# A change to a kernel

A Trainium2 kernel in Tile. Each change is traced through the code before it is run; then its result is given, and at the end why.

## The inputs

From the reference program:

~~~python
D_MODEL = 1024
BATCH = 1
SEQ = 256
DEPTH = 2
DEC_BATCH = 1
DEC_SEQ = 256
PAST_LEN = 128
N_MIXERS = 2
N_ATTN_LAYERS = (DEPTH + 1) // 2
N_CONV_LAYERS = DEPTH // 2
ATTN_HEAD_DIM = 128
ATTN_HEADS = D_MODEL // ATTN_HEAD_DIM
WINDOWS = (128, 512, 2048)
DILATIONS = (1, 4, 16)
N_GROUPS = len(WINDOWS)
QKV_COLS = N_GROUPS * 3 * ATTN_HEADS * ATTN_HEAD_DIM
ROPE_THETA = 500000.0
ROT_DIM = ATTN_HEAD_DIM // 4
NEG_INF = -1e30
CONV_WIDTH = 3
PEER_HEADS = 8
PEER_N_KEYS = 128
PEER_N_EXPERTS = PEER_N_KEYS * PEER_N_KEYS
PEER_QUERY_DIM = 256
PEER_HALF = PEER_QUERY_DIM // 2
PEER_TOPK = 16
PEER_CHUNK = 128
PLE_DIM = 256
DEEPNORM_ALPHA = (2.0 * DEPTH) ** 0.25
DEEPNORM_BETA = (8.0 * DEPTH) ** -0.25
LN_EPS = 1e-5
kernel_name = "hybrid_dilated_attn_shortconv_peer_encoder"
_drawn_inputs = setup_inputs
def setup_inputs(seed: int = 0) -> dict:
    key = jax.random.key(seed)
    ks = jax.random.split(key, 20)
    f32 = jnp.float32
    D = D_MODEL
    nrm = lambda k, shape, scale: jax.random.normal(k, shape, f32) * scale
    return {
        "x_prompt": nrm(ks[0], (BATCH, SEQ, D), 1.0),
        "x_sample": nrm(ks[1], (DEC_BATCH, DEC_SEQ, D), 1.0),
        "p_prompt": nrm(ks[2], (DEPTH, BATCH, SEQ, PLE_DIM), 1.0),
        "p_sample": nrm(ks[3], (DEPTH, DEC_BATCH, DEC_SEQ, PLE_DIM), 1.0),
        "attn_w_qkv": nrm(ks[4], (N_ATTN_LAYERS, D, QKV_COLS), D ** -0.5),
        "attn_w_out": nrm(ks[5], (N_ATTN_LAYERS, ATTN_HEADS * ATTN_HEAD_DIM, D), DEEPNORM_BETA * (ATTN_HEADS * ATTN_HEAD_DIM) ** -0.5),
        "conv_w_in": nrm(ks[6], (N_CONV_LAYERS, D, 3 * D), D ** -0.5),
        "conv_kernel": nrm(ks[7], (N_CONV_LAYERS, CONV_WIDTH, D), CONV_WIDTH ** -0.5),
        "conv_w_out": nrm(ks[8], (N_CONV_LAYERS, D, D), DEEPNORM_BETA * D ** -0.5),
        "peer_w_query": nrm(ks[9], (DEPTH, D, PEER_HEADS * PEER_QUERY_DIM), D ** -0.5),
        "peer_sub_keys": nrm(ks[10], (DEPTH, PEER_HEADS, 2, PEER_N_KEYS, PEER_HALF), PEER_HALF ** -0.5),
        "peer_u": nrm(ks[11], (DEPTH, PEER_N_EXPERTS, D), D ** -0.5),
        "peer_v": nrm(ks[12], (DEPTH, PEER_N_EXPERTS, D), DEEPNORM_BETA * PEER_HEADS ** -0.5),
        "ln1_gain": 1.0 + nrm(ks[13], (DEPTH, D), 0.01),
        "ln1_bias": nrm(ks[14], (DEPTH, D), 0.01),
        "ln2_gain": 1.0 + nrm(ks[15], (DEPTH, D), 0.01),
        "ln2_bias": nrm(ks[16], (DEPTH, D), 0.01),
        "ple_w_proj": nrm(ks[17], (DEPTH, PLE_DIM, D), PLE_DIM ** -0.5),
        "ple_w_gate": nrm(ks[18], (DEPTH, D, D), D ** -0.5),
    }
def setup_inputs(seed=0):
    import zlib
    import numpy as np
    out = dict(_drawn_inputs(seed))
    spreads = {}
    factors = {'ln1_gain': 3.403, 'ln1_bias': 3.407, 'ln2_gain': 3.801, 'ln2_bias': 4.009}
    for name, (base, spread) in spreads.items():
        noise = np.random.default_rng([zlib.crc32(name.encode()), seed]).standard_normal(out[name].shape)
        drawn = base * np.exp(spread * noise) if base else spread * noise
        out[name] = __import__('jax').numpy.asarray(drawn.astype(out[name].dtype))
    for name, factor in factors.items():
        out[name] = (out[name] * factor).astype(out[name].dtype)
    return out
~~~

## The kernel

This version passes the check below.

~~~python
import math
from contextlib import ExitStack
import concourse.bass as bass
import concourse.tile as tile
from concourse import mybir
from concourse._compat import with_exitstack
F32 = mybir.dt.float32
F8 = mybir.dt.float8e4
F16 = mybir.dt.float16
I32 = mybir.dt.int32
U32 = mybir.dt.uint32
AF = mybir.ActivationFunctionType
ALU = mybir.AluOpType
AX = mybir.AxisListType
P = 128
D = 1024
S = 256
NT = S // P
KC = D // P
H = 8
HD = 128
NG = 3
RH = 16
PH = 8
NK = 128
TOPK = 16
NSEL = PH * TOPK
ALPHA = 4.0 ** 0.25
EPS = 1e-5
SCALE = 1.0 / math.sqrt(HD)
RECTS = ((0, 1, 16), (1, 1, 8), (2, 2, 5), (4, 4, 3), (8, 8, 1))
NC_ = sum(na * n for _, na, n in RECTS)
WB = 1024
DEPTH = 2
CH = 16
TG = 16
GSC = 32768.0
ONE8 = 0x42600000
GB = 8
UR = 5
@with_exitstack
def encoder_trunk(ctx: ExitStack, tc: tile.TileContext, A: dict):
    nc = tc.nc
    ep = ctx.enter_context
    PS = bass.MemoryType.PSUM
    cp = ep(tc.tile_pool(name="const", bufs=1))
    stp = ep(tc.tile_pool(name="state", bufs=1))
    gp = ep(tc.tile_pool(name="gather", bufs=GB))
    kp = ep(tc.tile_pool(name="k2", bufs=6))
    pav = ep(tc.tile_pool(name="pav", bufs=2, space=PS))
    drp = ep(tc.tile_pool(name="drp", bufs=2, space=bass.MemoryType.DRAM))
    sp = ep(tc.tile_pool(name="small", bufs=2))
    n_ = [0]
    def T(pool, shape, tag, dt=F32, bufs=None):
        n_[0] += 1
        kw = {} if bufs is None else {"bufs": bufs}
        return pool.tile(shape, dt, name=f"{tag}_{n_[0]}", tag=tag, **kw)
    def k2(shape, pool=None):
        n = 1
        for v in shape:
            n *= v
        t = T(pool or kp, [P, 512], "k2")[:, :n]
        if len(shape) == 2:
            t = t.rearrange("p (a b) -> p a b", b=shape[1])
        return t
    ident = T(cp, [P, P], "ident")
    nc.scalar.dma_start(ident, A["ident"])
    iota = T(cp, [P, NC_], "iota")
    iota16 = T(cp, [P, CH, 2 * TG], "iota16", F16)
    iotaj = T(cp, [P, NK // 4], "iotaj", F16)
    def load_iotas():
        nc.scalar.dma_start(iota, A["iota"].broadcast_to([P, NC_]))
        nc.scalar.dma_start(iota16.rearrange("p a b -> p (a b)"), A["iota16"].broadcast_to([P, CH * 2 * TG]))
        nc.scalar.dma_start(iotaj, A["iotaj"].broadcast_to([P, NK // 4]))
    class Env:
        pass
    def wload(e, src, n=WB):
        raw = e.raw()[:, :n]
        nc.sync.dma_start(raw, src)
        return raw
    def mm(out, a, b, first, last):
        nc.tensor.matmul(out, a, b, start=first, stop=last)
    def wblocks(e, name, nb, cols=512):
        kpb = WB // cols
        src = A[name]
        for b in range(src.shape[1]):
            w = wload(e, src[nb, b])
            yield b * kpb, kpb, w.rearrange("p (c n) -> p c n", n=cols)
    def token_major_steps(e, xt, name, nb, ps, kcs=KC):
        ps += [e.mm() for _ in range(NT)]
        for c0, n, w in wblocks(e, name, nb):
            for t in range(NT):
                for c in range(n):
                    kc = c0 + c
                    mm(ps[t], xt[:, kc, t * P:(t + 1) * P], w[:, c], kc == 0, kc == kcs - 1)
            yield 2.5
    def token_major(e, xt, name, nb, kcs=KC):
        ps = []
        for _ in token_major_steps(e, xt, name, nb, ps, kcs):
            pass
        return ps
    def col_major(e, xt, name, cb):
        ps = e.mm()[:, :S]
        for c0, n, w in wblocks(e, name, cb, cols=P):
            for kc in range(KC):
                mm(ps, w[:, kc], xt[:, kc], kc == 0, kc == KC - 1)
        return ps
    def transpose_x(e, x, xt, natural=False):
        for t in range(NT):
            for half in range(2):
                pt = e.tr([4, P])
                for j in range(4):
                    kc = half * 4 + j
                    nc.tensor.transpose(pt[:, j], x[t][:, kc * P:(kc + 1) * P], ident)
                if not natural:
                    nc.scalar.activation(xt[:, half * 4:half * 4 + 4, t * P:(t + 1) * P], pt, AF.Copy)
                else:
                    for j in range(4):
                        o = xt[:, half * 4 + j].rearrange("p (q a b) -> p b a q", q=16, a=4, b=4)[:, 2 * t:2 * t + 2]
                        nc.scalar.activation(o, pt[:, j].rearrange("p (b a q) -> p b a q", b=2, a=4, q=16), AF.Copy)
        return xt
    def ln_params(e, which, i):
        g, b = e.ln(), e.ln()
        nc.scalar.dma_start(g, A[f"{which}_gain"][i:i + 1, :].broadcast_to([P, D]))
        nc.scalar.dma_start(b, A[f"{which}_bias"][i:i + 1, :].broadcast_to([P, D]))
        return g, b
    def layer_norm(xs, g, b):
        n = len(xs)
        mv = T(sp, [P, NT, 2], "lnmv")[:, :n]
        for t in range(n):
            st = T(sp, [P, 2, 6], "lnst")
            for c in range(2):
                nc.vector.bn_stats(st[:, c], xs[t][:, c * 512:(c + 1) * 512])
            nc.vector.bn_aggr(mv[:, t], st)
        ve, sd, r, a = (T(sp, [P, NT], f"ln{k}")[:, :n] for k in "vsra")
        nc.scalar.activation(ve, mv[:, :, 1], AF.Copy, bias=EPS)
        nc.scalar.activation(sd, ve, AF.Sqrt)
        nc.vector.reciprocal(r, sd)
        for t in range(n):
            q, v, w = (z[:, t:t + 1] for z in (r, ve, a))
            nc.scalar.activation(w, q, AF.Copy, scale=q)
            nc.scalar.activation(w, w, AF.Copy, scale=v)
            nc.scalar.activation(w, w, AF.Copy, scale=-0.5, bias=1.5)
            nc.scalar.activation(q, q, AF.Copy, scale=w)
        for t in range(n):
            x = xs[t]
            nc.vector.scalar_tensor_tensor(x, x, mv[:, t, 0:1], g, op0=ALU.subtract, op1=ALU.mult)
            nc.vector.scalar_tensor_tensor(x, x, r[:, t:t + 1], b, op0=ALU.mult, op1=ALU.add)
    def out_proj(e, x, ops, name, early=None):
        for nb in range(2):
            if nb == 0 and early:
                ps, steps = early
                for _ in steps:
                    pass
            else:
                ps = token_major(e, ops, name, nb)
            for t in range(NT):
                o = x[t][:, nb * 512:(nb + 1) * 512]
                nc.vector.scalar_tensor_tensor(o, o, ALPHA, ps[t], op0=ALU.mult, op1=ALU.add)
    def attention(e, g, x):
        ap = e.attn
        xt = e.xt()
        first = e.mask is None
        for kb in range(0, KC, 2):
            nc.scalar.dma_start(xt[:, kb:kb + 2].rearrange("p c s -> p (c s)"), A[f"xT{g}"][:, kb * S:(kb + 2) * S])
        if first:
            e.mask = T(ap, [P, NT, 512], "mask", bufs=1)
            e.rope = T(ap, [P, NT, 2, 2 * RH], "rope", bufs=1)
            nc.scalar.dma_start(e.rope, A["rope"])
        mask, rope = e.mask, e.rope
        ot = e.xt()
        done = {}
        def project(hp):
            base = (hp // 2) * 9 + (0 if hp % 2 == 0 else 5)
            qkT = T(ap, [P, NG, 4, S], "qkT", bufs=2)
            for gr in range(NG):
                ps = token_major(e, xt, "w_qkv", base + gr)
                for t in range(NT):
                    st = e.k2([4, HD])
                    nc.scalar.activation(st, ps[t].rearrange("p (a d) -> p a d", d=HD), AF.Copy)
                    c = rope[:, t, 0].unsqueeze(1).to_broadcast([P, 4, 2 * RH])
                    m1 = T(ap, [P, 4, 2 * RH], "rm1", bufs=2)
                    m2 = T(ap, [P, 4, 2 * RH], "rm2", bufs=2)
                    nc.gpsimd.tensor_tensor(m1, st[:, :, :2 * RH], c, op=ALU.mult)
                    for hf in range(2):
                        sn = rope[:, t, 1, hf * RH:(hf + 1) * RH].unsqueeze(1).to_broadcast([P, 4, RH])
                        nc.gpsimd.tensor_tensor(m2[:, :, hf * RH:(hf + 1) * RH], st[:, :, (1 - hf) * RH:(2 - hf) * RH], sn, op=ALU.mult)
                    nc.gpsimd.tensor_tensor(st[:, :, :2 * RH], m1, m2, op=ALU.add)
                    pt = e.tr([4, P])
                    for j in range(4):
                        nc.tensor.transpose(pt[:, j], st[:, j], ident)
                    nc.scalar.activation(qkT[:, gr, :, t * P:(t + 1) * P], pt, AF.Copy)
                yield 11
            v01 = T(ap, [P, NT, 2, 2, HD], "v01", bufs=2)
            ps = token_major(e, xt, "w_qkv", base + 3)
            for t in range(NT):
                nc.scalar.activation(v01[:, t].rearrange("p a b d -> p (a b d)"), ps[t], AF.Copy)
            yield 11
            if hp % 2 == 0:
                v2 = T(ap, [P, NT, 4, HD], "v2", bufs=2)
                ps = token_major(e, xt, "w_qkv", base + 4)
                for t in range(NT):
                    nc.scalar.activation(v2[:, t].rearrange("p a d -> p (a d)"), ps[t], AF.Copy)
                yield 11
            else:
                v2 = done[hp - 1][2]
            done[hp] = qkT, v01, v2
        def attend(hp):
            qkT, v01, v2 = done[hp]
            def scores(hh, t):
                sl = slice(t * P, (t + 1) * P)
                sc = e.sc([512])
                nc.tensor.matmul(sc[:, 0:256], qkT[:, 0, hh, sl], qkT[:, 0, 2 + hh], start=True, stop=True)
                nc.tensor.matmul(sc[:, 256:384], qkT[:, 1, hh, sl], qkT[:, 1, 2 + hh, sl], start=True, stop=True)
                nc.tensor.matmul(sc[:, 384:512], qkT[:, 2, hh, sl], qkT[:, 2, 2 + hh, sl], start=True, stop=True)
                pr = e.k2([4, P])
                prf = pr.rearrange("p a b -> p (a b)")
                nc.vector.scalar_tensor_tensor(prf, sc, SCALE, mask[:, t], op0=ALU.mult, op1=ALU.add)
                nm = T(sp, [P, 1], "nm")
                nc.vector.tensor_reduce(nm, prf, axis=AX.X, op=ALU.max, negate=True)
                den = T(sp, [P, 1], "den")
                nc.scalar.activation(prf, prf, AF.Exp, bias=nm, accum_out=den)
                rd = T(sp, [P, 1], "rd")
                nc.vector.reciprocal(rd, den)
                nc.scalar.activation(prf, prf, AF.Copy, scale=rd)
                return pr
            def values(hh, t, pr):
                h = hp * 2 + hh
                sl = slice(t * P, (t + 1) * P)
                pt = e.tr([4, P])
                for j in range(4):
                    nc.tensor.transpose(pt[:, j], pr[:, j], ident)
                pT = e.k2([4, P])
                nc.scalar.activation(pT, pt, AF.Copy)
                ov = e.sc([512])
                vs = (v01[:, 0, 0, hh], v01[:, 1, 0, hh], v01[:, t, 1, hh], v2[:, t, (hp % 2) * 2 + hh])
                for j in range(4):
                    nc.tensor.matmul(ov[:, :P], vs[j], pT[:, j], start=j == 0, stop=j == 3)
                nc.scalar.activation(ot[:, h, sl], ov[:, :P], AF.Copy)
            held = []
            for hh in range(2):
                for t in range(NT):
                    held.append((hh, t, scores(hh, t)))
                    if len(held) > AHEAD:
                        values(*held.pop(0))
                    yield 2.5
            for z in held:
                values(*z)
        yield from project(0)
        if first:
            nc.scalar.dma_start(mask, A["mask"])
            load_iotas()
        for t in range(NT):
            nc.scalar.dma_start(x[t], A[f"x{g}"][t])
        for hp in range(H // 2):
            if hp + 1 < H // 2:
                nxt = project(hp + 1)
                for cost in attend(hp):
                    yield cost
                    yield next(nxt, 0.0)
                yield from nxt
            else:
                ps = []
                steps = token_major_steps(e, ot, "w_out", 0, ps)
                for u, cost in enumerate(attend(hp)):
                    yield cost
                    if u < EARLY:
                        yield next(steps)
        out_proj(e, x, ot, "w_out", (ps, steps))
        yield 22
    def conv(e, x):
        xt = transpose_x(e, x, e.xt2(), natural=True)
        bounce = e.bounce
        if bounce:
            hd = T(drp, [P, KC, S], "hd")
        else:
            ht = e.xt()
        ck = T(sp, [P, KC, 3], "ck", bufs=1)
        nc.scalar.dma_start(ck, A["convk"])
        nat = lambda z: z.rearrange("p (q a b) -> p b a q", q=16, a=4, b=4)
        po = lambda z: z.rearrange("p (b a q) -> p b a q", q=16, a=4, b=4)
        for m in range(KC):
            ps = col_major(e, xt, "c_in", 3 * m)
            gc = k2([S])
            nc.scalar.activation(gc, ps, AF.Copy)
            ps = col_major(e, xt, "c_in", 3 * m + 1)
            hb = k2([S + 2])
            nc.gpsimd.memset(hb[:, 0:1], 0.0)
            nc.gpsimd.memset(hb[:, S + 1:S + 2], 0.0)
            nc.vector.tensor_mul(hb[:, 1:S + 1], gc, ps)
            cv = k2([S])
            nc.scalar.activation(cv, hb[:, 0:S], AF.Copy, scale=ck[:, m, 0:1])
            nc.vector.scalar_tensor_tensor(cv, hb[:, 1:S + 1], ck[:, m, 1:2], cv, op0=ALU.mult, op1=ALU.add)
            nc.vector.scalar_tensor_tensor(cv, hb[:, 2:S + 2], ck[:, m, 2:3], cv, op0=ALU.mult, op1=ALU.add)
            ps = col_major(e, xt, "c_in", 3 * m + 2)
            if bounce:
                hv = k2([S])
                nc.vector.tensor_mul(po(hv), nat(cv), nat(ps))
                nc.scalar.dma_start(hd[:, m], hv)
            else:
                nc.vector.tensor_mul(cv, cv, ps)
                nc.scalar.activation(po(ht[:, m]), nat(cv), AF.Copy)
            yield 10
        if bounce:
            ht = e.xt()
            for kb in range(0, KC, 4):
                nc.sync.dma_start(ht[:, kb:kb + 4], hd[:, kb:kb + 4])
        out_proj(e, x, ht, "c_out")
        yield 28
    def route(e, i, xt, need_t):
        kb = f"{int(need_t)}"
        eis = [[T(sp, [P, 2 * TOPK], f"ei{kb}{t}{nb}", I32, bufs=1) for nb in range(4)] for t in range(NT)] if not need_t else None
        efs = [T(sp, [P, NSEL], f"ef{kb}{t}", bufs=1) for t in range(NT)]
        gts = [T(sp, [P, PH, TOPK], f"gate{kb}{t}", bufs=1) for t in range(NT)]
        for nb in range(4):
            keys = k2([4, NK])
            nc.scalar.dma_start(keys, A[f"keys{i}"][nb])
            qT = [k2([2, S]) for _ in range(2)]
            for j in range(4):
                nc.scalar.activation(qT[j // 2][:, j % 2], col_major(e, xt, f"w_q{i}", 4 * nb + j), AF.Copy)
            for t in range(NT):
                pk = e.sc([4, NK])
                for j in range(4):
                    nc.tensor.matmul(pk[:, j], qT[j // 2][:, j % 2, t * P:(t + 1) * P], keys[:, j], start=True, stop=True)
                sc = k2([4, NK])
                nc.scalar.activation(sc, pk, AF.Copy)
                sv = T(sp, [P, 2, 2, TOPK], "sv")
                si = T(sp, [P, 2, 2, TOPK], "si", U32)
                for j in range(4):
                    s, v, x = sc[:, j], sv[:, j // 2, j % 2], si[:, j // 2, j % 2]
                    nc.vector.max(v[:, 0:8], s)
                    nc.vector.max_index(x[:, 0:8], v[:, 0:8], s)
                    nc.vector.match_replace(s, v[:, 0:8], s, -3.0e38)
                    nc.vector.max(v[:, 8:16], s)
                    nc.vector.max_index(x[:, 8:16], v[:, 8:16], s)
                sif = T(sp, [P, 2, 2, TOPK], "sif", bufs=SB)
                nc.scalar.activation(sif[:, :, 0], si[:, :, 0], AF.Copy, scale=float(NK))
                nc.scalar.activation(sif[:, :, 1], si[:, :, 1], AF.Copy)
                cand = T(sp, [P, 2, NC_], "cand")
                ci = T(sp, [P, 2, NC_], "ci", bufs=SB)
                for dst, src, eng in ((cand, sv, nc.vector), (ci, sif, nc.gpsimd)):
                    off = 0
                    for a0, na, n in RECTS:
                        for h in range(2) if na > 1 and n > 1 else (slice(0, 2),):
                            if na > 1 and n > 1:
                                eng.tensor_tensor(dst[:, h, off:off + na * n].rearrange("p (a b) -> p a b", b=n),
                                                  src[:, h, 1, 0:n].unsqueeze(1).to_broadcast([P, na, n]),
                                                  src[:, h, 0, a0:a0 + na].unsqueeze(2).to_broadcast([P, na, n]), op=ALU.add)
                            elif n > 1:
                                eng.tensor_tensor(dst[:, :, off:off + n], src[:, :, 1, 0:n], src[:, :, 0, a0:a0 + 1].to_broadcast([P, 2, n]), op=ALU.add)
                            else:
                                eng.tensor_tensor(dst[:, :, off:off + na], src[:, :, 0, a0:a0 + na], src[:, :, 1, 0:1].to_broadcast([P, 2, na]), op=ALU.add)
                        off += na * n
                fv = T(sp, [P, 2, TOPK], "fv")
                fi = T(sp, [P, 2, TOPK], "fi", U32)
                for h in range(2):
                    c = cand[:, h]
                    nc.vector.max(fv[:, h, 0:8], c)
                    nc.vector.max_index(fi[:, h, 0:8], fv[:, h, 0:8], c)
                    nc.vector.match_replace(c, fv[:, h, 0:8], c, -3.0e38)
                    nc.vector.max(fv[:, h, 8:16], c)
                    nc.vector.max_index(fi[:, h, 8:16], fv[:, h, 8:16], c)
                fif = T(sp, [P, 2, TOPK], "fif")
                nc.scalar.activation(fif, fi, AF.Copy)
                ef = efs[t][:, nb * 32:(nb + 1) * 32]
                for h in range(2):
                    for k in range(TOPK):
                        junk = T(sp, [P, NC_], "junk", bufs=2)
                        lk = nc.gpsimd if k >= LKP else nc.vector
                        lk.scalar_tensor_tensor(junk, iota, fif[:, h, k:k + 1], ci[:, h], op0=ALU.is_equal, op1=ALU.mult,
                                                       accum_out=ef[:, h * TOPK + k:h * TOPK + k + 1])
                if not need_t:
                    nc.vector.tensor_copy(eis[t][nb], ef)
                gt = gts[t][:, 2 * nb:2 * nb + 2]
                nf = T(sp, [P, 2], "nf")
                gs = T(sp, [P, 2], "gsum")
                nc.scalar.activation(nf, fv[:, :, 0], AF.Copy, scale=-1.0)
                for h in range(2):
                    nc.scalar.activation(gt[:, h], fv[:, h], AF.Exp, bias=nf[:, h:h + 1], accum_out=gs[:, h:h + 1])
                nc.vector.reciprocal(gs, gs)
                for h in range(2):
                    nc.scalar.activation(gt[:, h], gt[:, h], AF.Copy, scale=gs[:, h:h + 1])
                yield RCOST
        if not need_t:
            return eis, gts
        iT = T(stp, [P, NT, P], "iT", F16)
        jT = T(stp, [P, NT, P], "jT", F16)
        vT = T(stp, [P, NT, P], "vT")
        gT = T(stp, [P, 2, NT, P], "gT", F16)
        for t in range(NT):
            pk = k2([4, NSEL])
            ij = [pk[:, k].bitcast(I32) for k in range(3)]
            nc.vector.tensor_copy(ij[2], efs[t])
            nc.vector.tensor_scalar(ij[0], ij[2], 7, None, op0=ALU.logical_shift_right)
            nc.vector.tensor_scalar(ij[1], ij[2], 2, NK // 4 - 1, op0=ALU.logical_shift_right, op1=ALU.bitwise_and)
            nc.vector.tensor_scalar(ij[2], ij[2], 3, 26, op0=ALU.bitwise_and, op1=ALU.logical_shift_left)
            nc.vector.tensor_scalar(ij[2], ij[2], ONE8, None, op0=ALU.bitwise_or)
            pt = e.tr([4, P])
            for k in range(2):
                f = pk[:, 3] if k == 0 else efs[t]
                nc.vector.tensor_copy(f, ij[k])
                nc.tensor.transpose(pt[:, k], f, ident)
            nc.tensor.transpose(pt[:, 2], pk[:, 2], ident)
            nc.tensor.transpose(pt[:, 3], gts[t].rearrange("p a b -> p (a b)"), ident)
            nc.vector.tensor_copy(iT[:, t], pt[:, 0])
            nc.vector.tensor_copy(jT[:, t], pt[:, 1])
            nc.scalar.activation(vT[:, t], pt[:, 2], AF.Copy)
            nc.scalar.activation(gT[:, 0, t], pt[:, 3], AF.Copy, scale=GSC)
            nc.vector.scalar_tensor_tensor(gT[:, 1, t], pt[:, 3], GSC, gT[:, 0, t], op0=ALU.mult, op1=ALU.subtract)
        return [z.rearrange("p t c -> p (t c)") for z in (iT, jT, vT)] + [gT.rearrange("p q t c -> p q (t c)")]
    def gather(tab, idx):
        t = T(gp, [P, D], "g")
        nc.gpsimd.indirect_dma_start(out=t, out_offset=None, in_=tab, in_offset=bass.IndirectOffsetOnAxis(ap=idx, axis=0))
        return t
    def peer_gather(i, x, sel, done):
        u, v = A[f"u{i}"], A[f"v{i}"]
        eis, gts = sel
        def index(t, c):
            return eis[t][c // 32][:, c % 32:c % 32 + 1]
        def up(t, h):
            dots = T(sp, [P, TOPK], "dots", bufs=2)
            for k in range(TOPK):
                r = gather(u, index(t, h * TOPK + k))
                nc.vector.scalar_tensor_tensor(r, r, 1.0, x[t], op0=ALU.mult, op1=ALU.mult, accum_out=dots[:, k:k + 1])
                if k % 4 == 3:
                    yield GCOST
            cf = T(sp, [P, TOPK], "cf", bufs=2)
            nc.scalar.activation(cf, dots, AF.Gelu)
            nc.vector.tensor_mul(cf, cf, gts[t][:, h])
            cfs[t, h] = cf
        def down(t, h):
            cf = cfs.pop((t, h))
            if h == 0:
                acc[t] = T(stp, [P, D], "acc")
            for k in range(TOPK):
                r = gather(v, index(t, h * TOPK + k))
                c = cf[:, k:k + 1]
                if h == 0 and k == 0:
                    nc.vector.tensor_scalar(acc[t], r, c, None, op0=ALU.mult)
                else:
                    nc.vector.scalar_tensor_tensor(acc[t], r, c, acc[t], op0=ALU.mult, op1=ALU.add)
                if k % 4 == 3:
                    yield GCOST
            if h == PH - 1:
                nc.vector.scalar_tensor_tensor(x[t], x[t], ALPHA, acc[t], op0=ALU.mult, op1=ALU.add)
                done(t)
        cfs, acc = {}, {}
        yield 0.0
        steps = [(t, h) for t in range(NT) for h in range(PH)]
        yield from up(*steps[0])
        for n, step in enumerate(steps):
            if n + 1 < len(steps):
                yield from up(*steps[n + 1])
            yield from down(*step)
    def dense_u(e, i, xt, hid, b0):
        for b in range(2):
            w = wload(e, A[f"uT{i}"][b0 + b]).rearrange("p (c n) -> p c n", n=P)
            for kc in range(KC):
                mm(hid[:, b], w[:, kc], xt[:, kc], kc == 0, kc == KC - 1)
    def dense_pre(e, i, xt, pre):
        for p in range(NPRE):
            if p % 4 == 0:
                store = T(e.xp, [P, 4, 2, S], "x")
            hid = T(e.pout, [P, 512], "out").rearrange("p (a b) -> p a b", b=S)
            dense_u(e, i, xt, hid, 2 * p)
            nc.scalar.activation(store[:, p % 4], hid, AF.Gelu)
            pre.append(store[:, p % 4])
            yield 0.0
    def peer_dense(e, i, xt, sel, spill, newx, pre):
        dp = e.dense
        iT, jT, vT, gT = sel
        out = [[T(e.pout, [P, 512], "out") for _ in range(2)] for _ in range(NT)]
        nblk = NK
        pend = None
        def down(hid, G, pr, b0):
            if hid is None:
                hs = pre[b0 // 2]
            else:
                hs = T(dp, [P, 2, S], "hs", bufs=2)
                nc.scalar.activation(hs, hid, AF.Gelu)
            nc.vector.scalar_tensor_tensor(hs, hs, 1.0 / GSC, G[:, 2 * pr:2 * pr + 2], op0=ALU.mult, op1=ALU.mult)
            for b in range(2):
                blk = b0 + b
                w = wload(e, A[f"v{i}"][blk * P:(blk + 1) * P, :])
                for t in range(NT):
                    for n in range(2):
                        mm(out[t][n], hs[:, b, t * P:(t + 1) * P], w[:, n * 512:(n + 1) * 512], blk == 0, blk == nblk - 1)
        Jw = T(dp, [P, S, NK // 4], "J", I32, bufs=1)
        for tg in range(S // TG // 2):
            ts = slice(tg * 2 * TG, (tg + 1) * 2 * TG)
            bc = [P, 2 * TG, NK // 4]
            eq = T(dp, [P, 2 * CH * 2 * TG], "I0", F16, bufs=2).rearrange("p (a b) -> p a b", b=NK // 4)
            nc.vector.tensor_tensor(eq, iotaj.unsqueeze(1).to_broadcast(bc), jT[:, ts].unsqueeze(2).to_broadcast(bc), op=ALU.is_equal)
            nc.vector.tensor_tensor(Jw[:, ts], eq, vT[:, ts].unsqueeze(2).to_broadcast(bc), op=ALU.mult)
        J = Jw.rearrange("p a b -> p (a b)").bitcast(F8).rearrange("p (a b) -> p a b", b=NK)
        yield 30
        def scatter(c):
            G = T(dp, [P, CH, S], "G", bufs=2)
            ic = T(dp, [P, S], "ic", F16, bufs=1)
            nc.vector.tensor_scalar(ic, iT, float(-c * CH), None, op0=ALU.add)
            for tg in range(S // TG):
                ts = slice(tg * TG, (tg + 1) * TG)
                if tg % 2 == 0:
                    t2 = slice(tg * TG, (tg + 2) * TG)
                    I1 = T(dp, [P, CH, 2 * TG], "I1", F16, bufs=1)
                    I0w = T(dp, [P, 2 * CH * 2 * TG], "I0", F16, bufs=2).rearrange("p (q a b) -> p q a b", q=2, a=CH)
                    nc.vector.tensor_tensor(I1, iota16, ic[:, t2].unsqueeze(1).to_broadcast([P, CH, 2 * TG]), op=ALU.is_equal)
                    bc = [P, 2, CH, 2 * TG]
                    nc.vector.tensor_tensor(I0w, I1.unsqueeze(1).to_broadcast(bc), gT[:, :, t2].unsqueeze(2).to_broadcast(bc), op=ALU.mult)
                I0 = I0w[:, :, :, (tg % 2) * TG:(tg % 2 + 1) * TG]
                ps = T(e.phid, [P, 512], "hid").rearrange("p (a q b) -> p a q b", q=2, b=CH)
                gv = G[:, :, ts]
                if c < SCU:
                    for k in range(TG):
                        for q in range(2):
                            nc.tensor.matmul(ps[:, k, 0], J[:, tg * TG + k], I0[:, q, :, k], start=q == 0, stop=q == 1)
                    nc.scalar.activation(gv, ps[:, :, 0].rearrange("p a b -> p b a"), AF.Copy)
                    yield G
                    continue
                for k in range(TG):
                    nc.tensor.matmul(ps[:, k], J[:, tg * TG + k], I0[:, :, :, k], start=True, stop=True)
                nc.scalar.activation(gv, ps[:, :, 0].rearrange("p a b -> p b a"), AF.Copy)
                nc.vector.tensor_tensor(gv, gv, ps[:, :, 1].rearrange("p a b -> p b a"), op=ALU.add)
                yield G
        G = None
        for G in scatter(0):
            pass
        yield 15
        for c in range(nblk // CH):
            nxt = scatter(c + 1) if c + 1 < nblk // CH else iter(())
            Gn = None
            for pr in range(CH // 2):
                b0 = c * CH + 2 * pr
                if len(pre) > b0 // 2:
                    hid = None
                else:
                    hid = T(e.phid, [P, 512], "hid").rearrange("p (a b) -> p a b", b=S)
                    dense_u(e, i, xt, hid, b0)
                if pend:
                    down(*pend)
                pend = (hid, G, pr, b0)
                Gn = next(nxt, Gn)
                Gn = next(nxt, Gn)
                yield 13
            G = Gn
        down(*pend)
        x = newx()
        for t in range(NT):
            nc.sync.dma_start(x[t], spill[t])
            for n in range(2):
                o = x[t][:, n * 512:(n + 1) * 512]
                nc.vector.scalar_tensor_tensor(o, o, ALPHA, out[t][n], op0=ALU.mult, op1=ALU.add)
        return x
    def ple(e, g, i, x, which):
        pt = e.pt()
        nc.sync.dma_start(pt, A[f"pT{g}"][i].rearrange("p (c s) -> p c s", s=S))
        project = lambda nb: token_major(e, pt, f"w_p{i}", nb, kcs=2)
        pp = project(0) if e.deep else None
        if which:
            norms(e, which, i, x)
        xt = transpose_x(e, x, e.xt())
        for nb in range(2):
            if nb:
                pp = project(nb) if e.deep else None
            ps = token_major(e, xt, f"w_g{i}", nb)
            sg = []
            for t in range(NT):
                s = k2([512])
                nc.scalar.activation(s, ps[t], AF.Sigmoid)
                sg.append(s)
            pp = pp or project(nb)
            for t in range(NT):
                o = x[t][:, nb * 512:(nb + 1) * 512]
                nc.vector.tensor_mul(sg[t], sg[t], pp[t])
                nc.vector.tensor_add(o, o, sg[t])
                if i == DEPTH - 1:
                    nc.sync.dma_start(A[f"out{g}"][t][:, nb * 512:(nb + 1) * 512], o)
            yield 15
    def norms(e, which, i, x):
        gb = ln_params(e, which, i)
        layer_norm(x, *gb)
    def finish(e, g, i, x, norm=True):
        yield from ple(e, g, i, x, "ln2" if norm else None)
    p1 = ExitStack()
    p2 = ExitStack()
    def newbx():
        return T(stp, [P, KC, S], "bx1T")
    env = {}
    SCU = 1
    NPRE = 8
    AHEAD = 1
    EARLY = 0
    PFIRST = True
    LKP = 16
    SB = 2
    R1 = 8
    KAB = 4
    def ring(pool, shape, tag, dt=F32, bufs=None):
        return lambda: T(pool, shape, tag, dt, bufs)
    def psring(pool, tag):
        def f(shape):
            n = 1
            for v in shape:
                n *= v
            z = T(pool, [P, 512], tag)[:, :n]
            return z.rearrange("p (a b) -> p a b", b=shape[1]) if len(shape) == 2 else z
        return f
    def open1():
        e = Env()
        e.mask = None
        e.attn = p1.enter_context(tc.tile_pool(name="attn", bufs=2))
        w = p1.enter_context(tc.tile_pool(name="w1", bufs=R1))
        xp = p1.enter_context(tc.tile_pool(name="xt1", bufs=2))
        pm = p1.enter_context(tc.tile_pool(name="pm1", bufs=3, space=PS))
        ptr = p1.enter_context(tc.tile_pool(name="pt1", bufs=3, space=PS))
        e.raw = e.ln = ring(w, [P, WB], "raw")
        e.xt = ring(xp, [P, KC, S], "x")
        e.mm, e.tr, e.sc = ring(pm, [P, 512], "mm"), psring(ptr, "tr"), psring(ptr, "tr")
        ka = p1.enter_context(tc.tile_pool(name="k2a", bufs=KAB))
        e.k2 = lambda shape: k2(shape, ka)
        env[1] = e
    def open2():
        p1.close()
        w = p2.enter_context(tc.tile_pool(name="w2", bufs=4))
        xp = p2.enter_context(tc.tile_pool(name="xt2", bufs=2))
        dp = p2.enter_context(tc.tile_pool(name="dense", bufs=2))
        po = p2.enter_context(tc.tile_pool(name="po2", bufs=4, space=PS))
        ph = p2.enter_context(tc.tile_pool(name="ph2", bufs=2, space=PS))
        a = Env()
        a.bounce = True
        a.deep = False
        a.pt = lambda: k2([2, S])
        a.raw = a.ln = ring(w, [P, WB], "raw")
        a.xt = a.xt2 = ring(xp, [P, KC, S], "x")
        a.mm, a.tr, a.sc = ring(pav, [P, 512], "av"), psring(pav, "av"), psring(pav, "av")
        b = Env()
        b.bounce = False
        b.deep = PFIRST
        b.pt = lambda: T(dp, [P, 2, S], "hs", bufs=2)
        b.mm, b.tr, b.sc = ring(po, [P, 512], "out"), psring(ph, "hid"), psring(ph, "hid")
        b.dense, b.pout, b.phid, b.xp = dp, po, ph, xp
        b.raw = b.ln = ring(dp, [P, WB], "ur", bufs=UR)
        b.xt = ring(xp, [P, KC, S], "x")
        b.xt2 = ring(dp, [P, KC, S], "G")
        env["a"], env["b"] = a, b
    GCOST = 6.0
    T0B = 280.0
    RCOST = 21.0
    PM = -10000.0
    PRT = -12000.0
    PF = -8000.0
    PB = -8000.0
    PD = -10000.0
    PG = 0.0
    pri = [PM, PB]
    def thread_a():
        x = [T(stp, [P, D], f"xa{t}") for t in range(NT)]
        e = env[1]
        for i in range(DEPTH):
            pri[0] = PM
            if i == 0:
                yield from attention(e, 0, x)
            else:
                e = env["a"]
                yield from conv(e, x)
            norms(e, "ln1", i, x)
            pri[0] = PRT
            yield 0.0
            xt = transpose_x(e, x, newbx() if i == 0 else e.xt())
            sel = yield from route(e, i, xt, False)
            pri[0] = PG
            gb = [None]
            def done(t):
                if gb[0] is None:
                    gb[0] = ln_params(env["a"], "ln2", i)
                layer_norm([x[t]], *gb[0])
            yield from peer_gather(i, x, sel, done)
            pri[0] = PM
            yield from finish(env["a"], 0, i, x, False)
    def thread_b():
        def newx():
            z = T(env["b"].dense, [P, CH, S], "G", bufs=2).rearrange("p a b -> p (a b)")
            return [z[:, t * D:(t + 1) * D] for t in range(NT)]
        for i in range(DEPTH):
            pri[1] = PB
            if i == 0:
                e = r = env[1]
                x = [T(e.attn, [P, D], f"y{t}", bufs=1) for t in range(NT)]
                yield from attention(e, 1, x)
            else:
                e = r = env["b"]
                yield from conv(e, x)
            norms(e, "ln1", i, x)
            spill = T(drp, [NT, P, D], "spill")
            bxt = transpose_x(e, x, newbx())
            for t in range(NT):
                nc.sync.dma_start(spill[t], x[t])
            if i == 0:
                open2()
                r = env["b"]
            pre = []
            pg = dense_pre(env["b"], i, bxt, pre)
            rg = route(r, i, bxt, True)
            while True:
                try:
                    cost = next(rg)
                except StopIteration as z:
                    sel = z.value
                    break
                next(pg, None)
                yield cost
            e = env["b"]
            for _ in pg:
                yield 6.0
            pri[1] = PD
            x = yield from peer_dense(e, i, bxt, sel, spill, newx, pre)
            pri[1] = PF
            yield 0.0
            yield from finish(e, 1, i, x)
    open1()
    th = [[0.0, thread_a(), 0], [T0B, thread_b(), 1]]
    while th:
        cur = min(th, key=lambda z: z[0])
        tc.cur_priority = int((cur[0] + pri[cur[2]]) * 1000)
        try:
            cur[0] += next(cur[1])
        except StopIteration:
            th.remove(cur)
    p2.close()
def _tok_order():
    import numpy as np
    t = np.arange(S)
    return np.argsort((t % 4) * 64 + ((t // 4) % 4) * 16 + t // 16, kind="stable")
def _layout(inputs):
    import numpy as np
    order = _tok_order()
    inv = {k: np.asarray(v) for k, v in inputs.items()}
    out = {}
    def wblk(w, n=512):
        k, m = w.shape
        kpb = WB // n
        return w.reshape(k // (P * kpb), kpb, P, m // n, n).transpose(3, 0, 2, 1, 4).reshape(m // n, k // (P * kpb), P, WB)
    def put(name, a):
        out[name] = np.ascontiguousarray(a)
    for g, nm in enumerate(("prompt", "sample")):
        x = inv[f"x_{nm}"][0][order]
        put(f"x{g}", x.reshape(NT, P, D))
        put(f"xT{g}", x.T.reshape(KC, P, S).transpose(1, 0, 2).reshape(P, KC * S))
        p = inv[f"p_{nm}"][:, 0][:, order]
        put(f"pT{g}", p.transpose(0, 2, 1).reshape(DEPTH, 2, P, S).transpose(0, 2, 1, 3).reshape(DEPTH, P, 2 * S))
    w = inv["attn_w_qkv"][0].reshape(D, NG, 3, H, HD)
    cols = []
    for qd in range(2):
        for hp in range(2):
            h0 = qd * 4 + hp * 2
            for gr in range(NG):
                cols += [w[:, gr, 0, h0:h0 + 2], w[:, gr, 1, h0:h0 + 2]]
            cols += [w[:, 0, 2, h0:h0 + 2], w[:, 1, 2, h0:h0 + 2]]
            if hp == 0:
                cols += [w[:, 2, 2, qd * 4:qd * 4 + 4]]
    put("w_qkv", wblk(np.concatenate([c.reshape(D, -1) for c in cols], axis=1)))
    put("w_out", wblk(inv["attn_w_out"][0]))
    wi = inv["conv_w_in"][0].reshape(D, 3, KC, P)
    put("c_in", wblk(wi[:, [1, 2, 0]].transpose(0, 2, 1, 3).reshape(D, 3 * D), P))
    put("c_out", wblk(inv["conv_w_out"][0]))
    put("convk", inv["conv_kernel"][0].T.reshape(KC, P, 3).transpose(1, 0, 2))
    for i in range(DEPTH):
        put(f"w_q{i}", wblk(inv["peer_w_query"][i], P))
        put(f"w_g{i}", wblk(inv["ple_w_gate"][i]))
        put(f"w_p{i}", wblk(inv["ple_w_proj"][i]))
        put(f"keys{i}", inv["peer_sub_keys"][i].reshape(4, 4, NK, P).transpose(0, 3, 1, 2))
        put(f"u{i}", inv["peer_u"][i])
        put(f"uT{i}", inv["peer_u"][i].reshape(NK, P, KC, P).transpose(0, 3, 2, 1).reshape(NK, P, D))
        put(f"v{i}", inv["peer_v"][i])
    for n in ("ln1_gain", "ln1_bias", "ln2_gain", "ln2_bias"):
        put(n, inv[n])
    put("ident", np.eye(P, dtype=np.float32))
    put("iota16", np.repeat(np.arange(CH, dtype=np.float16), 2 * TG)[None])
    put("iotaj", np.arange(NK // 4, dtype=np.float16)[None])
    put("iota", np.arange(NC_, dtype=np.float32)[None])
    t = order
    m = np.full((NT, P, 512), -1e30, dtype=np.float32)
    d = np.abs(t[:, None] - t[None, :])
    for j in range(NT):
        q = slice(j * P, (j + 1) * P)
        m[j, :, 0:256][d[q] <= 64] = 0.0
        m[j, :, 256:384][(d[q, q] % 4 == 0) & (d[q, q] <= 256)] = 0.0
        m[j, :, 384:512][d[q, q] % 16 == 0] = 0.0
    put("mask", m.transpose(1, 0, 2))
    inv_freq = (500000.0 ** (-(np.arange(0, 2 * RH, 2) / (2.0 * RH)))).astype(np.float32)
    ang = t.astype(np.float32)[:, None] * inv_freq[None]
    c, s = np.cos(ang), np.sin(ang)
    put("rope", np.stack([np.concatenate([c, c], 1), np.concatenate([-s, s], 1)], 1).astype(np.float32).reshape(NT, P, 2, 2 * RH).transpose(1, 0, 2, 3))
    return out
def kernel(**inputs):
    import numpy as np
    import concourse.bacc as _bacc
    from concourse.bass_utils import run_bass_kernel_spmd
    arrays = _layout(inputs)
    nc = _bacc.Bacc("TRN2", target_bir_lowering=False, num_devices=1)
    A, feed = {}, {}
    for name, a in arrays.items():
        feed[f"in_{name}_dram"] = a
        A[name] = nc.dram_tensor(f"in_{name}_dram", a.shape, mybir.dt.from_np(a.dtype), kind="ExternalInput").ap()
    for g in range(2):
        A[f"out{g}"] = nc.dram_tensor(f"out_{g}_dram", (NT, P, D), F32, kind="ExternalOutput").ap()
    with tile.TileContext(nc, schedule_with_timeline_sim=True) as tc:
        encoder_trunk(tc, A)
    r = run_bass_kernel_spmd(nc, [feed], core_ids=[0])
    inv_order = np.argsort(_tok_order())
    return tuple(r.results[0][f"out_{g}_dram"].reshape(S, D)[inv_order][None] for g in range(2))
~~~

## The check

Each version is built for the chip and then run in the instruction-level simulator with its race detector on. The run must end, and the outputs must be finite and agree with the reference within bounds. A version can fail by a data race, a semaphore race, a deadlock, NaN or inf, wrong values, a read of memory that it has not written, or a refusal by the build. The simulator fills memory that was never written with NaN and refuses most reads of bytes that still belong to an earlier tile. Tile gives a tile its slot at its first write; tiles of one tag take their slots in the order in which the code first writes them, while other ready work may be reordered; a deadlock over slots is found when the kernel is built.

## Change 1, to the kernel above

~~~diff
--- before.py
+++ after.py
@@ -275,7 +275,7 @@
             hd = T(drp, [P, KC, S], "hd")
         else:
             ht = e.xt()
-        ck = T(sp, [P, KC, 3], "ck", bufs=1)
+        ck = T(sp, [P, KC, 3], "ck")
         nc.scalar.dma_start(ck, A["convk"])
         nat = lambda z: z.rearrange("p (q a b) -> p b a q", q=16, a=4, b=4)
         po = lambda z: z.rearrange("p (b a q) -> p b a q", q=16, a=4, b=4)
@@ -307,6 +307,17 @@
                 nc.sync.dma_start(ht[:, kb:kb + 4], hd[:, kb:kb + 4])
         out_proj(e, x, ht, "c_out")
         yield 28
+    def top16(rows):
+        for s, v, x in rows:
+            nc.vector.max(v[:, 0:8], s)
+        for s, v, x in rows:
+            nc.vector.max_index(x[:, 0:8], v[:, 0:8], s)
+        for s, v, x in rows:
+            nc.vector.match_replace(s, v[:, 0:8], s, -3.0e38)
+        for s, v, x in rows:
+            nc.vector.max(v[:, 8:16], s)
+        for s, v, x in rows:
+            nc.vector.max_index(x[:, 8:16], v[:, 8:16], s)
     def route(e, i, xt, need_t):
         kb = f"{int(need_t)}"
         eis = [[T(sp, [P, 2 * TOPK], f"ei{kb}{t}{nb}", I32, bufs=1) for nb in range(4)] for t in range(NT)] if not need_t else None
@@ -326,13 +337,7 @@
                 nc.scalar.activation(sc, pk, AF.Copy)
                 sv = T(sp, [P, 2, 2, TOPK], "sv")
                 si = T(sp, [P, 2, 2, TOPK], "si", U32)
-                for j in range(4):
-                    s, v, x = sc[:, j], sv[:, j // 2, j % 2], si[:, j // 2, j % 2]
-                    nc.vector.max(v[:, 0:8], s)
-                    nc.vector.max_index(x[:, 0:8], v[:, 0:8], s)
-                    nc.vector.match_replace(s, v[:, 0:8], s, -3.0e38)
-                    nc.vector.max(v[:, 8:16], s)
-                    nc.vector.max_index(x[:, 8:16], v[:, 8:16], s)
+                top16([(sc[:, j], sv[:, j // 2, j % 2], si[:, j // 2, j % 2]) for j in range(4)])
                 sif = T(sp, [P, 2, 2, TOPK], "sif", bufs=SB)
                 nc.scalar.activation(sif[:, :, 0], si[:, :, 0], AF.Copy, scale=float(NK))
                 nc.scalar.activation(sif[:, :, 1], si[:, :, 1], AF.Copy)
@@ -353,22 +358,19 @@
                         off += na * n
                 fv = T(sp, [P, 2, TOPK], "fv")
                 fi = T(sp, [P, 2, TOPK], "fi", U32)
-                for h in range(2):
-                    c = cand[:, h]
-                    nc.vector.max(fv[:, h, 0:8], c)
-                    nc.vector.max_index(fi[:, h, 0:8], fv[:, h, 0:8], c)
-                    nc.vector.match_replace(c, fv[:, h, 0:8], c, -3.0e38)
-                    nc.vector.max(fv[:, h, 8:16], c)
-                    nc.vector.max_index(fi[:, h, 8:16], fv[:, h, 8:16], c)
+                top16([(cand[:, h], fv[:, h], fi[:, h]) for h in range(2)])
                 fif = T(sp, [P, 2, TOPK], "fif")
                 nc.scalar.activation(fif, fi, AF.Copy)
                 ef = efs[t][:, nb * 32:(nb + 1) * 32]
-                for h in range(2):
-                    for k in range(TOPK):
-                        junk = T(sp, [P, NC_], "junk", bufs=2)
-                        lk = nc.gpsimd if k >= LKP else nc.vector
-                        lk.scalar_tensor_tensor(junk, iota, fif[:, h, k:k + 1], ci[:, h], op0=ALU.is_equal, op1=ALU.mult,
-                                                       accum_out=ef[:, h * TOPK + k:h * TOPK + k + 1])
+                hit = [k2([LKN, NC_]) for _ in range(2 * TOPK // LKN)]
+                bc = [P, LKN, NC_]
+                parts = [(z, n * LKN // TOPK, n * LKN % TOPK) for n, z in enumerate(hit)]
+                for z, h, k in parts:
+                    nc.vector.tensor_tensor(z, iota.unsqueeze(1).to_broadcast(bc), fif[:, h, k:k + LKN].unsqueeze(2).to_broadcast(bc), op=ALU.is_equal)
+                for z, h, k in parts:
+                    nc.vector.tensor_tensor(z, z, ci[:, h].unsqueeze(1).to_broadcast(bc), op=ALU.mult)
+                for z, h, k in parts:
+                    nc.vector.tensor_reduce(ef[:, h * TOPK + k:h * TOPK + k + LKN], z, axis=AX.X, op=ALU.add)
                 if not need_t:
                     nc.vector.tensor_copy(eis[t][nb], ef)
                 gt = gts[t][:, 2 * nb:2 * nb + 2]
@@ -591,7 +593,7 @@
     AHEAD = 1
     EARLY = 0
     PFIRST = True
-    LKP = 16
+    LKN = 8
     SB = 2
     R1 = 8
     KAB = 4
@@ -644,29 +646,36 @@
         b.xt2 = ring(dp, [P, KC, S], "G")
         env["a"], env["b"] = a, b
     GCOST = 6.0
-    T0B = 280.0
+    T0A = 280.0
     RCOST = 21.0
     PM = -10000.0
-    PRT = -12000.0
+    PA = -6000.0
+    PRT = -9000.0
     PF = -8000.0
     PB = -8000.0
     PD = -10000.0
     PG = 0.0
     pri = [PM, PB]
+    met = []
     def thread_a():
         x = [T(stp, [P, D], f"xa{t}") for t in range(NT)]
-        e = env[1]
         for i in range(DEPTH):
-            pri[0] = PM
             if i == 0:
-                yield from attention(e, 0, x)
+                pri[0] = PA
+                yield 0.0
+                yield from attention(env[1], 0, x)
+                norms(env[1], "ln1", i, x)
+                met.append(0)
+                while "a" not in env:
+                    yield 1.0
+                e = env["a"]
             else:
-                e = env["a"]
+                pri[0] = PM
                 yield from conv(e, x)
-            norms(e, "ln1", i, x)
+                norms(e, "ln1", i, x)
             pri[0] = PRT
             yield 0.0
-            xt = transpose_x(e, x, newbx() if i == 0 else e.xt())
+            xt = transpose_x(e, x, e.xt())
             sel = yield from route(e, i, xt, False)
             pri[0] = PG
             gb = [None]
@@ -695,21 +704,25 @@
             bxt = transpose_x(e, x, newbx())
             for t in range(NT):
                 nc.sync.dma_start(spill[t], x[t])
+            pre = []
             if i == 0:
+                sel = yield from route(r, i, bxt, True)
+                while not met:
+                    yield 1.0
                 open2()
-                r = env["b"]
-            pre = []
-            pg = dense_pre(env["b"], i, bxt, pre)
-            rg = route(r, i, bxt, True)
-            while True:
-                try:
-                    cost = next(rg)
-                except StopIteration as z:
-                    sel = z.value
-                    break
-                next(pg, None)
-                yield cost
-            e = env["b"]
+                e = env["b"]
+                pg = dense_pre(e, i, bxt, pre)
+            else:
+                pg = dense_pre(e, i, bxt, pre)
+                rg = route(r, i, bxt, True)
+                while True:
+                    try:
+                        cost = next(rg)
+                    except StopIteration as z:
+                        sel = z.value
+                        break
+                    next(pg, None)
+                    yield cost
             for _ in pg:
                 yield 6.0
             pri[1] = PD
@@ -718,7 +731,7 @@
             yield 0.0
             yield from finish(e, 1, i, x)
     open1()
-    th = [[0.0, thread_a(), 0], [T0B, thread_b(), 1]]
+    th = [[T0A, thread_a(), 0], [0.0, thread_b(), 1]]
     while th:
         cur = min(th, key=lambda z: z[0])
         tc.cur_priority = int((cur[0] + pri[cur[2]]) * 1000)
~~~

### Trace

**Step 1. Hunks, in order.**
- `ck`: `bufs=1` dropped, so the `sp` default of 2 applies (96 bytes more).
- `top16`: the five Vector passes run pass by pass over a list of rows, for `sc`/`sv`/`si` and `cand`/`fv`/`fi`.
- Lookup: `junk` and `accum_out` give way to four `k2([LKN, NC_])` tiles, compare, multiply, `tensor_reduce` into `ef`.
- `LKP` becomes `LKN = 8`; `T0B` becomes `T0A`; `PA`, `met` are new; `PRT` changes.
- `thread_a`: attention at `PA`, then waits for `env["a"]`; `xt` comes from `e.xt()` (tag `x` of `xt2`).
- `thread_b`: layer 0 routes in `env[1]` before `open2()`; `dense_pre` follows.
- `th`: B starts at 0, A at 280.

**Step 2. `top16`.** Does any row lose its order? Per row the sequence stays max, max_index, match_replace, max, max_index. Rows are disjoint slices: `sc[:, j]`, j = 0..3, and `cand[:, h]`, h = 0..1. The index of the first eight is read before `match_replace(s, ...)` overwrites `s`. Same values result.

**Step 3. Lookup arithmetic.** `NC_` = 16+8+10+12+8 = 54, so `k2([8, 54])` takes 432 of 512 columns. There are 32//8 = 4 tiles; `parts` gives (h,k) = (0,0), (0,8), (1,0), (1,8). Outputs land at `ef` columns 0–7, 8–15, 16–23, 24–31. The compare has `iota` as [P,8,54] with step 0 in the middle and `fif` with step 0 last, all fp32 in SBUF from partition 0. Exactly one of 54 positions matches, and `ci` is filled over offsets 0..53 by `RECTS`, so the sum is one integer below 16384 plus zeros, exact in fp32. The reduction runs on the free axis, which the Trainium skill's VectorE page allows. The multiply is in place element for element, with the same start and step for input and output.

**Step 4. New names.** `LKN` is set in the trunk before any thread runs; no use of `LKP` or `T0B` remains. At i = 0, B sets `e = env["b"]` after `open2()`; at i = 1, `e = r = env["b"]`. A sets `e = env["a"]` at i = 0 and keeps it. `pg` exists on both arms.

**Step 5. Trace clock, layer 0.** Attention costs 55+44+55+44 for projections, 40 for attends, 22 at the end: 260. B runs 0→260 and traces its first route step before A begins at 280. So `qkT` (two slots) is not shared between two interleaved attentions. B sets `e.mask` and loads mask and iotas after `project(0)`, before A reads them. B's route ends at 428, then it idles on `met`. A reaches 540, traces `norms(env[1], ...)`, appends, and yields; B at 540 calls `open2()`. All `env[1]` uses of both threads, including B's final `e.tr` transposes and `spill`, are traced before `p1.close()`. A at 541 finds `"a" in env`.

**Step 6. Does the `k2` tag, six slots, lock up inside one route?** Per nb: keys, qT0, qT1, then `sc`, hit1..hit4 for t = 0. `sc` is free after `top16`, but keys and both qT are held until the t = 1 matmuls, traced later. Slots may be tight at hit4. The t = 1 matmuls need only a PSUM tile for `pk` and no `k2` tile, so they can run ahead. Also hit1 frees after its own reduce, which depends on nothing in hit4. No cycle.

In `env[1]` the t = 1 `pk` is tag `tr`, behind A's attention tiles traced in between. Those use the `k2a` pool and `attn` tiles, not `kp`, so they advance without B's hits.

**Step 7. Tag `x` of `xt2`, layer 0.** Order: B's store0 (540), A's route `xt` (541), B's store1 (564, p = 4). Store0 is held into `peer_dense`; store1 therefore waits for A's `xt`, released by A's last `col_major`. The hids of p = 4..7 meanwhile fill tag `out`, so `peer_dense` waits too. Does A's route need B? It uses `av`, `raw` of `w2`, `kp` and `sp`; B writes no `kp` tile from 541 to 709. A finishes alone and B resumes: slow, but finite.

**Step 8. Layer 1, where the routes now overlap.** B: 588 after pre, 1465 after `peer_dense`, 1495 after ple, 1603 after conv. A: 709 after route, 1477 after gather, 1507, 1615. B routes at 1603, 1624, ...; A at 1615, 1636, ... Tag `x`: store0 (1603), A's `xt` (1615), store1 (1687). Store1 waits until A's nb = 3 `col_major`s at 1741. Those evacuate into `k2` tiles that come after B's nb = 3 `k2` tiles of 1729. Is B's nb = 3 blocked by store1?

Before it, p4 (1687) and p5 (1708) hold two of four `out` slots. The four nb = 3 `col_major` tiles then cycle through the remaining two, each freed by its copy into qT, since slots are taken from the free ones. p6 and p7 come after. B's `pk` is in `hid`, unaffected. So B's nb = 3 proceeds, then A's nb = 3, then `xt` frees and store1 is written. The cycle would close only if p6 also preceded nb = 3, or if slots rotated strictly.

**Step 9. `k2` with both routes.** A's keys and qT plus B's could fill six slots. Each trio is released by its own t = 1 `pk` matmul, in `av` for A and `hid` for B, each with two slots and only backward needs. The `sp` tags `sv`, `ci`, `fv` and the rest are released within the traced step that fills them; `ei`/`ef`/`gate` names differ by thread.

**Step 10. Other boundaries.** The x-tag chain of 1465–1587 (B ple, A ple, B `ht`, A conv `xt`, A `ht`) has at most two live in code order. PSUM is 3+3+2, then 4+2+2 banks. `junk` leaving outweighs the second `ck`. `bx1T` now belongs to B alone.

**Step 11. Weighing.** No wrong value, unwritten read or illegal operand was found. The riskiest new access is store1 behind A's `xt` while both routes share `k2`; the line that closes it is `if p % 4 == 0:` with `next(pg, None)` once per route step, which leaves two `out` slots for nb = 3. A deadlock is the main remaining risk; the forecast is a pass.

Verdict before the run: it passes the check (chance of passing: 77 in 100).

### Result

The version passed the check.

## Why change 1 passed

A near version deadlocked:

~~~text
DeadlockException: Deadlock detected!
Tile ck_2440_13091 (needed by I-13092, InstDMACopy from kernel.py::279) is waiting for a slot of tag 'ck' of pool 'small' (bufs=1); all of that tag's slots are held by ck_2415_12961.
Tile av_2463_13197 (needed by I-13200, InstMatmult from kernel.py::82) is waiting for a slot of tag 'av' of pool 'pav' (bufs=2); all of that tag's slots are held by av_2448_13125, av_2460_13184.
Tile raw_2487_13308 (needed by I-13309, InstDMACopy from kernel.py::79) is waiting for a slot of tag 'raw' of pool 'w2' (bufs=4); all of that tag's slots are held by raw_2464_13198, raw_2468_13217, raw_2480_13276, raw_2483_13289.
[cut]
~~~

From that version to this one:

~~~diff
--- before.py
+++ after.py
@@ -276,5 +276,5 @@
         else:
             ht = e.xt()
-        ck = T(sp, [P, KC, 3], "ck", bufs=1)
+        ck = T(sp, [P, KC, 3], "ck")
         nc.scalar.dma_start(ck, A["convk"])
         nat = lambda z: z.rearrange("p (q a b) -> p b a q", q=16, a=4, b=4)
~~~

The version holds most narrowly at the `ck` tile. Both threads call `conv` at i = 1, and each call writes one `ck` and reads it in every one of its `KC` = 8 trips (`ck[:, m, 0:1]` and the two Vector lines). The slot is therefore held from a conv's first DMA until its last `m`. By the cost counters B enters conv near 1495 and A near 1507, so the two convs are traced interleaved.

With `bufs=1` the second conv's DMA into its `ck` has to wait for the first conv's last read. The near version's message says this: `ck_2440_13091` waits for a slot of `'ck'` held by `ck_2415_12961`. Meanwhile the rings `av` and `raw` of `w2` are also full, and their later tiles wait too. The printed part does not show how the holder is blocked in turn; likely it needs something queued behind the waiting conv.

`ck = T(sp, [P, KC, 3], "ck")` takes the pool default, `sp` having `bufs=2`. There are exactly two conv calls in the kernel, so each gets its own slot and this wait disappears. In the starting kernel `bufs=1` passed with B started at `T0B`, 280 behind A; likely that offset kept the convs apart.

On a chip. No chip run of this version is shown, and a pass in the simulator leaves that open.

The trace in hindsight. The forecast was right, but the deciding place was missed. Step 1 lists `ck` only as "96 bytes more", and step 10 only as a space item; no step asks whether two overlapping convs need two slots, although step 8 puts B's conv at 1495–1603 and A's at 1507–1615.

Step 10's chain for tag `x` is true: with `b.bounce = False` B's `ht` is taken at conv's start, about 1495, while A's `ht`, with bounce, comes after its eight trips, about 1587, and at most two are live. Step 9's line on the `sp` tags, "the rest are released within the traced step that fills them", holds for the tags of `route` but not for the whole pool: `ck` is held across seven of the eight yields of conv's loop. Step 8's "The cycle would close only if p6 also preceded nb = 3" names too little: p4, p5 and p6 would hold three of the four `out` slots and leave one for the `col_major` tiles to cycle through, so p7 would have to precede too.

The result settles the doubts of steps 6 to 9 on `k2`, `x` and `out`: the build finds no slot deadlock.

To carry over. When a change to thread offsets makes two calls of one function overlap, check each `bufs=1` tag that the function holds through its whole loop: a slot for each overlapping call removes the wait.
